# A change to a kernel

A Trainium2 kernel in raw Bass. Each change is traced through the code before it is run; then its result is given, and at the end why.

## The inputs

From the reference program:

~~~python
D_MODEL = 1024
BATCH = 1
SEQ = 512
DEPTH = 2
N_A_LAYERS = DEPTH // 2
N_B_LAYERS = DEPTH - N_A_LAYERS
M_EXPAND = 2
M_D_INNER = M_EXPAND * D_MODEL
M_HEADDIM = 64
M_HEADS = M_D_INNER // M_HEADDIM
M_GROUPS = 4
M_D_STATE = 128
M_D_CONV = 4
M_CHUNK = 128
M_CONV_DIM = M_D_INNER + 2 * M_GROUPS * M_D_STATE
M_IN_DIM = 2 * M_D_INNER + 2 * M_GROUPS * M_D_STATE + M_HEADS
SB_HEAD_DIM = 64
SB_HEADS = D_MODEL // SB_HEAD_DIM
SB_WIDTH = SB_HEADS * SB_HEAD_DIM
SB_BLOCK = 128
EPS = 1e-6
DEPTH_2 = 1
CHUNK = 64
PLE_DIM = 256
A_HEADS = 4
A_DK = 128
A_DV = 128
A_WIDTH = A_HEADS * A_DV
B_HEADS = 8
B_HD = 64
B_WIDTH = B_HEADS * B_HD
B_LEFT_CHUNKS = 8
B_BAND = (B_LEFT_CHUNKS + 1) * CHUNK
MAX_REL = 128
N_REL = 2 * MAX_REL + 1
D_FF = ((8 * D_MODEL // 3 + 255) // 256) * 256
IN_SIZES = (A_HEADS * A_DK, A_HEADS * A_DK, A_WIDTH, A_WIDTH,
            B_WIDTH, B_WIDTH, B_WIDTH,
            D_MODEL, D_MODEL)
D_IN = sum(IN_SIZES)
_drawn_inputs = setup_inputs
def setup_inputs(seed=0):
    out = dict(first_inputs(seed))
    for name, value in second_inputs(seed + 1).items():
        if name != "x":
            out[name + "_2"] = value
    return out
def setup_inputs(seed=0):
    import zlib
    import numpy as np
    out = dict(_drawn_inputs(seed))
    spreads = {}
    factors = {'ada_b': 4.221,
     'm_conv_b': 8.0,
     'm_d': 2.723,
     'm_norm_g': 3.727,
     'kv_ada_b': 8.0,
     'kv_norm_g': 7.299,
     'norm_mix_g_2': 7.525,
     'hgrn_onorm_g_2': 8.0,
     'attn_qnorm_g_2': 8.0,
     'attn_knorm_g_2': 8.0,
     'attn_rel_bias_2': 6.792,
     'norm_ffn_g_2': 7.11,
     'norm_ple_g_2': 64.0,
     'p_2': 3.873,
     'w_ple_gate_2': 5.779,
     'w_ple_proj_2': 3.864}
    for name, (base, spread) in spreads.items():
        noise = np.random.default_rng([zlib.crc32(name.encode()), seed]).standard_normal(out[name].shape)
        drawn = base * np.exp(spread * noise) if base else spread * noise
        out[name] = __import__('jax').numpy.asarray(drawn.astype(out[name].dtype))
    for name, factor in factors.items():
        out[name] = (out[name] * factor).astype(out[name].dtype)
    return out
~~~

## The kernel

This version passes the check below. Parts that the changes do not touch are left out, as marked.

~~~python
from contextlib import ExitStack
import numpy as np
import concourse.bass as bass
from concourse import mybir
F32 = mybir.dt.float32
F32R = mybir.dt.float32r
U8 = mybir.dt.uint8
ALU = mybir.AluOpType
ACT = mybir.ActivationFunctionType
AX = mybir.AxisListType.X
S = 512
D = 1024
EPS = 1e-6
# ... lines 14 to 19 stand in the diff
        plan.append((("m_in_w", 0, 8, ((4096 + 128 * g, 128), (4608 + 128 * g, 128))),
                     [("cv", 6 * g), ("cv", 6 * g + 1)]))
        for i in range(2):
            plan.append((_cols("m_in_w", 2048 + 512 * g + 256 * i, 256),
                         [("cv", 6 * g + 2 + 2 * i), ("cv", 6 * g + 3 + 2 * i)]))
# ... lines 25 to 28 left out
    for g in range(2, 4):
        for i in range(2):
            plan.append((_cols("m_out_w", 512 * i, 512, 4 * g, 4), [("out", 8 * g + 4 * i + j) for j in range(4)]))
    plan.append((_cols("w_ple_proj_2", 0, 1024, 0, 2), [("pp", n) for n in range(8)]))
    for i in range(4):
        plan.append((_cols("kv_w", 256 * i, 256), [("k", 2 * i), ("k", 2 * i + 1)]))
# ... lines 35 to 44 stand in the diff
        if kind in ("hi", "vb"):
            plan.append((_cols("w_in_2", 512 * (i // 2), 512, 4 * (i % 2), 4), [(kind, n) for n in range(3)] if i % 2 else []))
        else:
            plan.append((_cols("w_in_2", 256 * i, 256), [(kind, 2 * (i % 2)), (kind, 2 * (i % 2) + 1)]))
    for i in range(4):
        plan.append((_cols("w_in_2", 3584 + 256 * i, 256), [("ga", 2 * i), ("ga", 2 * i + 1)]))
# ... lines 51 to 62 left out
        for k0, kb in ((0, 8), (8, 8), (16, 6)):
# ... lines 64 to 80 left out
VOFF, VLEN = offsets(VEC)
COFF, CLEN = offsets(CON)
class Once:
    def __init__(self, e):
        self.e, self.made = e, {}
    def wait_ge(self, sem, value):
        if value > 0 and self.made.get(id(sem), 0) < value:
            self.made[id(sem)] = value
            self.e.wait_ge(sem, value)
class Own:
    def __init__(self, sem):
        self.sem, self.n = sem, 0
# ... lines 93 to 95 left out
def chain(*gens):
    for g in gens:
        yield from g
def run(gen):
    for _ in gen:
        pass
def weave(*gens):
    live = [[g, n, 0] for g, n in gens]
    while live:
        g = min(live, key=lambda x: x[2] / x[1])
        g[2] += 1
        try:
            next(g[0])
        except StopIteration:
            live.remove(g)
def pipelined(units, depth):
    units, live = list(units), []
# ... lines 113 to 122 left out
def take(gen, n):
    for _ in range(n):
        next(gen)
        yield
def idle(n):
    for _ in range(n):
        yield
# ... lines 130 to 142 left out
HH_AT, HL_AT = h_table()
# ... lines 144 to 147 left out
def program(nc, wstream, astream, tstream, crow, vec, con, masks, xT, pT, rbx, out, scratch, pscr):
    ctx = ExitStack()
    sbt = lambda n, shape, dt=F32, c=ctx: c.enter_context(nc.sbuf_tensor(n, shape, dt))
    sem = lambda n: ctx.enter_context(nc.semaphore(n))
# ... lines 152 to 157 left out
    cv = sbt("cv", [128, VLEN])
# ... lines 159 to 162 left out
    SRT = sbt("SRT", [128, 5, S])
    R, SQ = SRT[:, 0, :], SRT[:, 1, :]
    TT3 = SRT[:, 2:5, :]
    T = [TT3[:, i, :] for i in range(3)]
# ... lines 167 to 172 left out
    dense = [ctx.enter_context(nc.psum_tensor(f"bank{i}", [128, S], F32)) for i in range(3)]
    zz, tt = (ctx.enter_context(nc.psum_tensor(n, [128, 2, S], F32)) for n in ("zz", "tt"))
    aux = [zz[:, 0, :], zz[:, 1, :], tt[:, 0, :], tt[:, 1, :], ctx.enter_context(nc.psum_tensor("bank7", [128, S], F32))]
    phc = ExitStack()
    cbc = sbt("cbc", [128, 1024], F32, phc)
    ph = ExitStack()
# ... lines 179 to 181 left out
    ph = ExitStack()
# ... lines 183 to 199 left out
    WE = sbt("WE", [128, 3, 32], F32, ph)
    EL = sbt("EL", [128, 3, 32], F32, ph)
    dtk = sbt("dtk", [128, 4, 32], F32, ph)
# ... lines 203 to 223 stand in the diff
    WH = sbt("WH", [128, 8, S], F32R, ph)
    OA = [WH[:, 0:4, :], WH[:, 4:8, :]]
    phb = ExitStack()
    QB = sbt("QB", [128, 4, S], F32, phb)
    KB = sbt("KB", [128, 4, S], F32, phb)
# ... lines 229 to 233 left out
    HT = [sbt("HT0", [128, 4 * S], F32, ph2), sbt("HT1", [128, 2 * S], F32, ph2)]
# ... lines 235 to 245 left out
    ph3 = ExitStack()
# ... lines 247 to 251 left out
    ph3 = ExitStack()
# ... lines 253 to 258 left out
    ph = ExitStack()
# ... lines 260 to 263 left out
    ph = ExitStack()
# ... lines 265 to 268 left out
    ident, ones, bones = ccol("ident"), ccol("ones"), ccol("bones")
# ... lines 270 to 272 left out
    flat = lambda t: t.rearrange("p a b -> p (a b)")
# ... lines 274 to 276 left out
    l_slot = [sem(f"l_slot{i}") for i in range(8)]
    l_sc, l_ac = sem("l_sc"), sem("l_ac")
    l_bw = [sem("l_bw0"), sem("l_bw1")]
    l_pw, l_out = sem("l_pw"), sem("l_out")
    s_hi, s_lo, s_blk, s_part, s_hh = sem("s_hi"), sem("s_lo"), sem("s_blk"), sem("s_part"), sem("s_hh")
    s_hl = {"V": sem("s_hlv")}
    s_res = sem("s_res")
    s_sq, s_sqa, s_sum, s_rr, s_gain, s_xn = (sem(n) for n in ("s_sq", "s_sqa", "s_sum", "s_rr", "s_gain", "s_xn"))
    s_sc, s_sg, s_c, s_aw, s_am, s_ada, s_mv, s_cp, s_ct, s_cc, l_cr = (
        sem(n) for n in ("s_sc", "s_sg", "s_c", "s_aw", "s_am", "s_ada", "s_mv", "s_cp", "s_ct", "s_cc", "l_cr"))
    s_dtx, s_dte, s_dt, s_acm, s_tk, s_u0 = (
        sem(n) for n in ("s_dtx", "s_dte", "s_dt", "s_acm", "s_tk", "s_u0"))
    s_u, s_q, s_th, s_fin = (sem(n) for n in ("s_u", "s_q", "s_th", "s_fin"))
    s_tx, s_btp, s_cbp, s_ts, s_to, s_yd = (sem(n) for n in ("s_tx", "s_btp", "s_cbp", "s_ts", "s_to", "s_yd"))
# ... lines 291 to 297 stand in the diff
    s_rcm, s_rc = sem("s_rcm"), sem("s_rc")
    s_hfr, s_hgr, s_gar, s_gbr, s_fgr = (sem(n) for n in ("s_hfr", "s_hgr", "s_gar", "s_gbr", "s_fgr"))
    s_lbe, s_lb, s_hq, s_hs, s_hk, s_hgl, s_ad, s_grow, s_hi1, s_hg = (
        sem(n) for n in ("s_lbe", "s_lb", "s_hq", "s_hs", "s_hk", "s_hgl", "s_ad", "s_grow", "s_hi1", "s_hg"))
    s_off, s_ho, s_hoc, s_osq, s_osum, s_or, s_on, s_oah, s_oal = (
        sem(n) for n in ("s_off", "s_ho", "s_hoc", "s_osq", "s_osum", "s_or", "s_on", "s_oah", "s_oal"))
# ... lines 304 to 306 left out
        sem(n) for n in ("s_bq", "s_bs", "s_bm", "s_be", "s_bp", "s_btr", "s_bt2", "s_bv", "s_bo", "s_obh", "s_obl"))
    s_fg, s_fu, s_fh, s_fl, s_wbm, s_ppm, s_pp, s_pg, s_px = (
        sem(n) for n in ("s_fg", "s_fu", "s_fh", "s_fl", "s_wbm", "s_ppm", "s_pp", "s_pg", "s_px"))
    own_v, own_a = Own(sem("s_own_v")), Own(sem("s_own_a"))
    plan = weight_plan()
# ... lines 312 to 332 left out
    blk_done = lambda kind, idx: at[kind, idx] + 1
    bank_of = lambda kind, idx: dense[at[kind, idx] % 3]
    res_at = {("out", i): 2 * i + 2 for i in range(8)} | {("out", i): i + 1 for i in range(16, 32)}
    res_at |= {("so", i): 33 + i for i in range(8)} | {("wo", i): 41 + i for i in range(8)} | {("fd", i): 49 + i for i in range(8)}
    def bank_read(kind, idx):
        if kind in ("out", "so", "wo", "fd"):
# ... lines 339 to 354 stand in the diff
    conv_no = lambda hb: 6 * (hb // 10) + hb % 10
    conv_blk = lambda hb: (16 + 4 * (hb % 10) + hb // 10) if hb % 10 < 2 else 4 * (hb // 10) + hb % 10 - 2
    def conv_dst(hb):
# ... lines 358 to 361 left out
            return Cc[g % 2][:, :]
        if i < 6:
            return XS[g % 2][:, i - 2, :]
# ... lines 365 to 372 stand in the diff
    streams = lambda stage: {"so": (SH, SL), "wo": (WH, WL), "p": (PH, PL)}.get(stage, (HH, HL))
    xn_at = {s: 8 * n for n, s in enumerate(("in", "kv", "sb"))}
    conv_name = lambda hb: ("cv", 6 * (hb // 10) + hb % 10) if hb % 10 < 6 else ("z", 4 * (hb // 10) + hb % 10 - 6)
    l_mk = sem("l_mk")
    l_ow, l_or = sem("l_ow"), sem("l_or")
    s_hi4, s_lo4 = sem("s_hi4"), sem("s_lo4")
    value_chunk = chunk_of["v", 0] - 1
    token_chunk = lambda kind: chunk_of[kind, 0] - 1
# ... lines 381 to 390 stand in the diff
    s_zero = sem("s_zero")
    zeros = R
    blk = ctx.enter_context(nc.Block())
    @blk.sync
    def _(e):
        w = Once(e)
        def chunk(i):
            if i >= len(plan):
                return
            n = chunk_words(plan[i][0])
            src = wstream[starts[i]:starts[i] + 128 * n].rearrange("(p n) -> p n", p=128)
            w.wait_ge(s_hi, i - 1)
            w.wait_ge(s_lo, i - 1)
            e.dma_start(raw[:, i % 2, 0:n], src).then_inc(l_raw[i % 2], 16)
        def behind(kind, idx):
# ... lines 406 to 412 stand in the diff
        e.dma_start(X[:, :, :], xT).then_inc(l_x, 16)
        for i in range(8):
            ada_first(i)
# ... lines 416 to 419 left out
        e.dma_start(cbc[:, :], crow.partition_broadcast(128)).then_inc(l_cr, 16)
# ... lines 421 to 425 left out
        def ada_blocks(n0, n1, ahead, last):
            for h in range(n0, n1):
                yield from idle(3)
                if h + ahead < last:
                    ada_load(h + ahead)
                yield
# ... lines 432 to 450 left out
        e.dma_start(PR[:, :, :], pT).then_inc(l_x, 16)
        weave((chain(out_proj(2), out_proj(3)), 66), (ada_blocks(16, 24, 1, 24), 32))
        behind("pp", 0)
# ... lines 454 to 464 stand in the diff
                yield from idle(16 if i4 else 9)
# ... lines 466 to 476 stand in the diff
            for i in range(2):
                rows = scratch[8 * g + 4 * i:8 * g + 4 * i + 4, :].partition_broadcast(64)
                e.dma_start(four[64 * i:64 * i + 64, :, :], rows).then_inc(l_ac, 16)
        for kind in ("hq", "hf", "hi", "hg", "qb", "kb", "vb"):
# ... lines 481 to 491 left out
        e.dma_start(BW[0][:, :, :], rbx[0:2].rearrange("h p j -> p h j")).then_inc(l_bw[0], 16)
        def load_bias(n):
            if 0 < n < 4:
# ... lines 495 to 497 left out
                e.dma_start(BW[n % 2][:, :, :], rbx[2 * n:2 * n + 2].rearrange("h p j -> p h j")).then_inc(l_bw[n % 2], 16)
# ... lines 499 to 520 left out
        for i4 in range(4):
# ... lines 522 to 525 left out
        for i4 in range(4):
            for c in range(3):
                chunk(chunk_of["fd", 2 * i4] + c)
        for i4 in range(4):
            behind("pg", 2 * i4)
            for n in (2 * i4, 2 * i4 + 1):
                w.wait_ge(s_blk, blk_done("fd", 7))
                w.wait_ge(l_pw, 128)
                e.dma_start(PP[:, n, :], pscr[n]).then_inc(l_slot[n], 16)
# ... lines 535 to 540 left out
    def _(e):
        w = Once(e)
        def h_ready(stage):
            def ready(k):
                w.wait_ge(s_hh, HH_AT[stage, k])
                q, n = HL_AT[stage, k]
                w.wait_ge(s_hl[q], n)
# ... lines 548 to 553 left out
        def blocks(i, names, js, ncols, ready, hi, lo, kb0=0, first=True, last=True, in_parts=False):
            kb = plan[i][0][2]
# ... lines 556 to 584 left out
        def block(kind, idx, stage, j=None, ncols=256):
            yield from blocks(chunk_of[kind, idx], [(kind, idx)], (idx % 2 if j is None else j,), ncols,
                              h_ready(stage), *streams(stage))
        def both(kind, idx, stage, in_parts=False):
# ... lines 589 to 709 left out
        for n, src in ((0, dd), (1, ac)):
# ... lines 711 to 771 left out
        def tokens(kind):
            for part in range(2):
# ... lines 774 to 777 left out
                for tb in range(4):
                    o, ts = token_bank(kind, tb), slice(128 * tb, 128 * tb + 128)
                    if part == 0 and tb == 0:
                        w.wait_ge(s_rc, 1)
                        w.wait_ge(s_hi1, 1 if kind == "vb" else 0)
                    elif part == 0:
                        bank_free(kind, tb - 1)
                    for k in range(4):
                        kb = 4 * part + k
# ... lines 787 to 792 left out
                    if part == 1:
                        x.then_inc(s_blk if tb else s_ppm, 1)
                    yield
        def values():
            for g in range(2):
                for part in range(2):
# ... lines 799 to 802 left out
                    for tb in range(4):
                        o, ts = aux[tb], slice(128 * tb, 128 * tb + 128)
                        if part == 0:
                            w.wait_ge(s_pp, 8)
                            w.wait_ge(s_rr, SUM_AT["out"])
                            w.wait_ge(s_vt, 4 * g - 3 + tb if g else 0)
                        for k in range(4):
                            kb = 4 * part + k
# ... lines 811 to 821 left out
        values()
        def sb_proj():
# ... lines 824 to 837 stand in the diff
                    w.wait_ge(s_vt, 8)
# ... lines 839 to 877 stand in the diff
        first = both("hq", 0, "in2")
        run(take(first, 3))
        w.wait_ge(s_bk, 32)
        sum_of("so", aux[1], R, 13)
# ... lines 882 to 885 left out
        w.wait_ge(s_go, 8)
# ... lines 887 to 892 left out
        def hgrn():
            for x in range(32):
                lv, cs = x // 4, slice(128 * (x % 4), 128 * (x % 4) + 128)
                w.wait_ge(s_hq, 4)
                w.wait_ge(s_hk, 4)
                w.wait_ge(s_rr, SUM_AT["so"])
# ... lines 899 to 961 left out
        def band():
            for r in range(-1, 19):
# ... lines 964 to 973 left out
                for a in some(r + 1):
                    n, tb = divmod(a, 4)
                    hi = 128 * (tb + 1)
# ... lines 977 to 1037 left out
        for i4 in range(4):
# ... lines 1039 to 1049 left out
    def _(e):
# ... lines 1051 to 1067 left out
        def low(stage, k, src):
            w.wait_ge(s_hh, HH_AT[stage, k])
            hi, lo = streams(stage)
            e.tensor_tensor(lo[:, k, :], src, hi[:, k, :].bitcast(F32), ALU.subtract).then_inc(s_hl["V"], 1)
        def low_gained(stage, k, src, gain):
            w.wait_ge(s_hh, HH_AT[stage, k])
            hi, lo = streams(stage)
            e.scalar_tensor_tensor(lo[:, k, :], src, gain, hi[:, k, :].bitcast(F32), ALU.mult, ALU.subtract).then_inc(s_hl["V"], 1)
# ... lines 1076 to 1109 left out
        def behind(kind, idx):
            rest(chunk_of[kind, idx] + 1)
# ... lines 1112 to 1214 left out
        def ada_blocks(n0, n1):
            for h in range(n0, n1):
                yield from idle(3)
                ada_dot(h)
                yield
# ... lines 1220 to 1295 left out
        w.wait_ge(s_blk, blk_done("tk", 0))
# ... lines 1297 to 1301 left out
        e.tensor_tensor(flat(WE[:, :, :]), bank[:, 256:352], flat(atk[:, 0:3, :]), ALU.subtract).then_inc(s_we, 1)
        w.wait_ge(s_ct, 1)
        e.scalar_tensor_tensor(cbc[:, :], flat(E[1][:, :, :]), 1.0, cbc[:, :], ALU.add, ALU.mult).then_inc(s_cc, 1)
# ... lines 1305 to 1309 left out
        def residual(kind, idx, k, gate=None):
            i = res_at[kind, idx]
            w.wait_ge(s_blk, blk_done(kind, idx))
# ... lines 1313 to 1367 left out
        ada_bias(8, 24, "kv_ada_b", 0, 10)
        gain(G1[:, 8:16], vcol("kv_norm_g"), ada[:, 32:40], 5)
        w.wait_ge(s_rr, SUM_AT["out"])
# ... lines 1371 to 1384 stand in the diff
        ada_bias(24, 48, "ada_b", 24, 11)
        gain(G1[:, 16:24], cv[:, VOFF["norm_g"][0] + 8:VOFF["norm_g"][0] + 16], ada[:, 48:56], 6)
        for k in range(3):
            normed("sb", k, G1[:, 16:24])
        for k in range(8):
            low_shifted("sb", k, ada[:, 40:48])
# ... lines 1391 to 1428 stand in the diff
                    for j in range(2):
                        k = keep(a, 0, S)[:, j, last]
                        x = e.tensor_tensor_scan(k, k, diag[:, last], 0.0, ALU.mult, ALU.add)
                    x.then_inc(s_sc, 1)
                yield
# ... lines 1434 to 1451 stand in the diff
                behind("so", 0)
            residual("so", n, n, 56)
            if n % 2 == 0 and n > 0:
                behind("so", n)
# ... lines 1456 to 1468 left out
        for n in range(4):
            if n == 2:
                behind("hq", 2)
            w.wait_ge(s_blk, blk_done("hq", n))
            e.scalar_tensor_tensor(HQ[:, n, :], bank_of("hq", n)[:, :], 128 ** -0.5, R, ALU.mult, ALU.mult).then_inc(s_hq, 1)
        w.wait_ge(s_rcm, 1)
        e.tensor_copy(rcol[:, :], aux[4][:, 0:4]).then_inc(s_rc, 1)
        def forget(n):
# ... lines 1477 to 1479 left out
            e.tensor_scalar(HK[:, n, :], fs, -1.0, 1.0, ALU.mult, ALU.add).then_inc(s_hk, 1)
        for n in range(4):
            if n % 2:
                behind("hf", n)
            w.wait_ge(s_blk, blk_done("hf", n))
            e.tensor_tensor(HT[0][:, S * n:S * n + S], bank_of("hf", n)[:, :], R, ALU.mult).then_inc(s_hfr, 1)
# ... lines 1486 to 1488 left out
        def grow(lv, half):
# ... lines 1490 to 1497 left out
            tt = HT[(lv - 1) % 2][:, 0:8 * nb].rearrange("p (h b two) -> p h b two", h=4, two=2)
# ... lines 1499 to 1555 left out
        def heads_normed(g, half):
            src, gname = ((QB, "qn"), (KB, "kn"))[g]
# ... lines 1558 to 1612 left out
        def band():
            for r in range(-1, 19):
                for a in some(r):
                    n, tb = divmod(a, 4)
                    hi = 128 * (tb + 1)
# ... lines 1618 to 1629 left out
                for a in some(r - 1):
                    hi = 128 * (a % 4 + 1)
# ... lines 1632 to 1643 left out
        def branch_a():
            for n in range(8):
                low = rest_parts(chunk_of["ga", n] + 1, 2)
# ... lines 1647 to 1705 left out
            e.tensor_tensor(FL[:, n, :], T[n % 3][:, :], FH[:, n, :].bitcast(F32), ALU.subtract).then_inc(s_fl2["V"], 1)
# ... lines 1707 to 1760 left out
    def _(e):
# ... lines 1762 to 1774 left out
        def behind(kind, idx):
            high(chunk_of[kind, idx] + 1)
# ... lines 1777 to 1786 left out
        def square(src, dst, scale=1.0):
# ... lines 1788 to 1845 left out
        own(e.activation(dd, dd, ACT.Exp, scale=-1.0))
# ... lines 1847 to 1906 left out
        def ssd():
            for u in range(-1, 19):
# ... lines 1909 to 1935 left out
                if 0 < g < 4 and c == 2:
                    w.wait_ge(s_sum, SUM_AT[f"y{g - 1}"])
                    lnexp()
                    rsqrt(aux[1], 512, R).then_inc(s_rr, 1)
# ... lines 1940 to 1953 left out
        e.activation(flat(E[1][:, :, :]), cbc[:, :], ACT.Tanh, scale=0.5).then_inc(s_ct, 1)
# ... lines 1955 to 1957 left out
        e.activation(flat(EL[:, :, :]), bank_of("tk", 0)[:, 256:352], ACT.Exp).then_inc(s_wex, 1)
# ... lines 1959 to 1963 left out
        def out_proj(g):
            yield
            for n in range(8):
# ... lines 1967 to 1975 left out
                if n == 5 and g == 2:
                    w.wait_ge(s_sum, SUM_AT["y3"])
                    rsqrt(aux[1], 512, R).then_inc(s_rr, 1)
                    w.wait_ge(l_x, 32)
                    for k in range(2):
                        e.activation(PH[:, k, :], PR[:, k, :], ACT.Copy).then_inc(s_hh, 1)
# ... lines 1982 to 1995 left out
        for n in range(8):
            if n == 4:
                w.wait_ge(s_sum, SUM_AT["out"])
                w.wait_ge(s_res, 32)
                rsqrt(aux[0][:, :], D, R[:, :]).then_inc(s_rr, 1)
            w.wait_ge(s_ppm, n + 1)
            e.activation(PO[:, n, :], aux[1 + n % 4][:, :], ACT.Copy).then_inc(s_pp, 1)
# ... lines 2003 to 2008 left out
        sigmoids()
        for n in range(8):
# ... lines 2011 to 2017 stand in the diff
            e.activation(VT[:, tb, 512 * g:512 * g + 512], aux[tb], ACT.Copy).then_inc(s_vt, 1)
        for g in range(2):
# ... lines 2020 to 2023 left out
        for k in range(8):
# ... lines 2025 to 2030 left out
            high_shifted("sb", k, ada[:, 40:48])
            if k == 5:
                value(7)
            if k == 6:
# ... lines 2035 to 2092 stand in the diff
        w.wait_ge(s_gain, 7)
        for n in range(8):
            if n % 2 == 0:
                behind("so", n)
            w.wait_ge(s_res, 33 + n)
            m = 2 * n - 2
            if n > 0:
                w.wait_ge(s_sqa, SA_AT["so"] + m - 2)
            square(X[:, n, :], T[m % 3][:, :] if n else R, g2[:, n:n + 1])
            e.activation(HH[:, n, :], X[:, n, :], ACT.Copy, scale=G1[:, 24 + n:25 + n]).then_inc(s_hh, 1)
            if n > 0:
                w.wait_ge(s_sqa, SA_AT["so"] + m - 1)
# ... lines 2105 to 2108 left out
        e.activation(R, R, ACT.Exp, scale=-0.5).then_inc(s_rr, 1)
        behind("hq", 2)
        w.wait_ge(s_sum, SUM_AT["so"])
        rsqrt(aux[0][:, :], D, SQ).then_inc(s_rr, 1)
        for n in range(4):
            if n % 2 == 0:
                behind("hf", n)
            w.wait_ge(s_hfr, n + 1)
            fs = HT[0][:, S * n:S * n + S]
            e.activation(fs, fs, ACT.Sigmoid).then_inc(s_hs, 1)
        def hgrn():
            yield from idle(48)
            for f in range(6):
# ... lines 2122 to 2124 left out
                e.activation(OFF[f][:, :, :], quads(aux[f % 2][:, :]), ACT.Copy).then_inc(s_off, 1)
                yield
            for tb in range(4):
                w.wait_ge(s_ho, tb + 1)
                e.activation(HQ[:, :, 128 * tb:128 * tb + 128], quads(aux[tb % 2][:, :]), ACT.Copy).then_inc(s_hoc, 1)
                yield
            lnexp()
            for h in range(7):
# ... lines 2133 to 2140 left out
                for n in {5: (0, 1), 6: (2, 3)}.get(h, ()):
                    w.wait_ge(s_on, n + 1)
                    e.activation(OA[0][:, n, :], GG[:, n, :], ACT.Copy).then_inc(s_oah, 1)
# ... lines 2144 to 2151 left out
        def token_scaled(kind, tb, dst, done):
            w.wait_ge(s_rc, 1)
            if tb:
                w.wait_ge(s_blk, blk_done(kind, tb - 1))
            else:
                w.wait_ge(s_ppm, 17 if kind == "hi" else 18)
            e.activation(dst[:, tb, :], token_bank(kind, tb), ACT.Copy, scale=rcol[:, tb:tb + 1]).then_inc(done, 1)
        def gate_tanh(n):
            w.wait_ge(s_hgr, n + 1)
            w.wait_ge(s_hg, n - 2)
            e.activation(T[n % 3][:, :], GG[:, n, :], ACT.Tanh, scale=0.5).then_inc(s_tnh, 1)
# ... lines 2163 to 2213 left out
        def band():
            for r in range(-1, 19):
                for a in some(r):
                    hi = 128 * (a % 4 + 1)
# ... lines 2218 to 2223 left out
                for a in some(r - 2):
                    hi = 128 * (a % 4 + 1)
# ... lines 2226 to 2262 left out
        for i2 in range(2):
# ... lines 2264 to 2269 left out
            for n in range(4 * i2, 4 * i2 + 4):
                w.wait_ge(s_wbm, n + 1)
                e.activation(WH[:, n, :], SGA[:, n, :], ACT.Copy, scale=0.5).then_inc(s_hh, 1)
        fg = vcol("ffn_g")
        lnexp()
        for n in range(8):
# ... lines 2276 to 2279 left out
            e.activation(HH[:, n, :], X[:, n, :], ACT.Copy, scale=fg[:, n:n + 1]).then_inc(s_hh, 1)
        behind("fg", 0)
        w.wait_ge(s_sum, SUM_AT["wo"])
        rsqrt(aux[0][:, :], D, R[:, :]).then_inc(s_rr, 1)
        exptanh()
        for i11 in range(11):
            if i11 > 0:
                behind("fg", 2 * i11)
            for n in (2 * i11, 2 * i11 + 1):
# ... lines 2289 to 2291 left out
                e.activation(T[n % 3][:, :], pstage[n % 3][:, :], ACT.Tanh, scale=0.5).then_inc(s_tnh, 1)
            behind("fu", 2 * i11)
            for n in (2 * i11, 2 * i11 + 1):
                w.wait_ge(s_fu, n + 1)
                e.activation(FH[:, n, :], T[n % 3][:, :], ACT.Copy).then_inc(s_fh, 1)
# ... lines 2297 to 2299 left out
        for i4 in range(4):
            for c in range(0 if i4 else 1, 3):
                high(chunk_of["fd", 2 * i4] - 1 + c)
            for n in (2 * i4, 2 * i4 + 1):
                w.wait_ge(s_res, 49 + n)
                square_x("fd", n)
                e.activation(HH[:, n, :], X[:, n, :], ACT.Copy, scale=pg[:, n:n + 1]).then_inc(s_hh, 1)
        behind("pg", 0)
        w.wait_ge(s_sum, SUM_AT["fd"])
        rsqrt(aux[0][:, :], D, R[:, :]).then_inc(s_rr, 1)
        for n in range(8):
            if n % 2 == 0 and n > 0:
                behind("pg", n)
            for h, c in enumerate(tok_halves if n == 7 else [slice(0, S)]):
                w.wait_ge(s_pgr, n + h + 1)
                e.activation(T[n % 3][:, c], T[n % 3][:, c], ACT.Sigmoid).then_inc(s_pg, 1)
    @blk.gpsimd
    def _(e):
        w = Once(e)
        def add(sq, n, tile, acc=SQ):
            w.wait_ge(s_sq, sq)
            w.wait_ge(s_sqa, n - 1)
            e.tensor_tensor(acc, acc, tile, ALU.add).then_inc(s_sqa, 1)
# ... lines 2323 to 2346 left out
        for g in range(1, 4):
            weave((in_proj(g), 80), (take(chunks, 16), 16))
        run(chunks)
        run(chain(out_proj(2), out_proj(3)))
        for n in range(1, 8):
            for m, acc in ((2 * n - 2, R), (2 * n - 1, SQ)):
# ... lines 2353 to 2359 stand in the diff
                if r % 4 == 0 or r < 0:
                    load_bias((r + 4) // 4)
                yield from idle(3)
# ... lines 2363 to 2373 left out
        for i11 in range(11):
            n = 2 * i11 + 1
            w.wait_ge(s_fh, n + 1)
            e.tensor_tensor(FL[:, n, :], T[n % 3][:, :], FH[:, n, :].bitcast(F32), ALU.subtract).then_inc(s_fl2["G"], 1)
        for i4 in range(4):
# ... lines 2379 to 2384 left out
def constants():
    i = np.arange(128)
    s, t = i[:, None], i[None, :]
    ident = (s == t).astype(np.float32)
# ... lines 2389 to 2400 left out
    for (name, k0, kb, cols), _ in weight_plan():
# ... lines 2402 to 2437 left out
~~~

## The check

Each version is built for the chip and then run in the instruction-level simulator with its race detector on. The run must end, and the outputs must be finite and agree with the reference within bounds. A version can fail by a data race, a semaphore race, a deadlock, NaN or inf, wrong values, a read of memory that it has not written, or a refusal by the build. The simulator fills memory that was never written with NaN and refuses most reads of bytes that still belong to an earlier tile.

## Change 1, to the kernel above

~~~diff
--- before.py
+++ after.py
@@ -14,6 +14,9 @@
 NB = D // 128
 def _cols(name, c0, n, k0=0, kb=8):
     return (name, k0, kb, ((c0, n),))
+SB_CHUNKS = [("q", 0), ("q", 1), ("sz", 0), ("q", 2), ("sz", 1), ("q", 3), ("sz", 2), ("sz", 3)]
+GATED_AT = {3: (0,), 4: (1,), 6: (2,), 7: (3,), 10: (4,), 11: (5,), 12: (6,)}
+SB_BLOCKS = [(kind, 2 * i + j) for kind, i in SB_CHUNKS for j in range(2)][2:]
 def weight_plan():
     plan = [(("m_in_w", 0, 8, ((5120, 32), (0, 96))), [("dt", 0)])]
     for g in range(4):
@@ -35,10 +38,9 @@
     for i in range(2):
         plan.append((_cols("kv_w", 1024 + 512 * i, 512, 0, 4), []))
         plan.append((_cols("kv_w", 1024 + 512 * i, 512, 4, 4), [("v", 4 * i + j) for j in range(4)]))
-    for i in range(4):
-        plan.append((_cols("sb_in_w", 256 * i, 256), [("q", 2 * i), ("q", 2 * i + 1)]))
-    for i in range(4):
-        plan.append((_cols("sb_in_w", 1024 + 256 * i, 256), [("sz", 2 * i), ("sz", 2 * i + 1)]))
+    for kind, i in SB_CHUNKS:
+        c0 = 256 * i + (1024 if kind == "sz" else 0)
+        plan.append((_cols("sb_in_w", c0, 256), [(kind, 2 * i), (kind, 2 * i + 1)]))
     for i in range(4):
         plan.append((_cols("sb_out_w", 256 * i, 256), [("so", 2 * i), ("so", 2 * i + 1)]))
     for i, kind in enumerate(("hq", "hq", "hf", "hf", "hi", "hi", "hg", "hg", "qb", "qb", "kb", "kb", "vb", "vb")):
@@ -203,21 +205,23 @@
     atk = sbt("atk", [128, 4, 32], F32, ph)
     ph.close()
     ph = ExitStack()
-    KT = sbt("KT", [128, NB, S], F32, ph)
+    KS = sbt("KS", [128, NB, 2, S], F32R, ph)
+    SH, SL = KS[:, :, 0, :], KS[:, :, 1, :]
     VT = sbt("VT", [128, 4, D], F32, ph)
-    QT = sbt("QT", [128, NB, S], F32, ph)
-    OZ = sbt("OZ", [128, NB, S], F32, ph)
+    ph3 = ExitStack()
+    AD1 = sbt("AD1", [128, 4, 1024], F32, ph3)
+    ph3.close()
+    QD = sbt("QD", [128, 2, 2, 2, S], F32R, ph)
+    ph3 = ExitStack()
+    AD2 = sbt("AD2", [128, 3, 1024], F32, ph3)
+    ph3.close()
     ph3 = ExitStack()
     PR = sbt("PR", [128, 2, S], F32, ph3)
     PH, PL = (sbt(n, [128, 2, S], F32R, ph3) for n in ("PH", "PL"))
     PO = sbt("PO", [128, 8, S], F32, ph3)
     ph3.close()
-    W = sbt("W", [128, 14, S], F32, ph)
-    ph.close()
-    ph = ExitStack()
-    below = sbt("below", [128, 16, S], F32, ph)
-    SH = sbt("SH", [128, NB, S], F32R, ph)
-    SL = sbt("SL", [128, NB, S], F32R, ph)
+    TW = sbt("TW", [128, 2, 2560], F32, ph)
+    keeps = sbt("keeps", [128, 4, S + 1], F32, ph)
     ph.close()
     phc.close()
     ph = ExitStack()
@@ -291,7 +295,7 @@
     s_xd, s_cb, s_xw, s_m, s_tyo, s_st, s_dsk, s_y, s_yn = (
         sem(n) for n in ("s_xd", "s_cb", "s_xw", "s_m", "s_tyo", "s_st", "s_dsk", "s_y", "s_yn"))
     s_sel, s_we, s_wex, s_ee, s_bt, s_ea = (sem(n) for n in ("s_sel", "s_we", "s_wex", "s_ee", "s_bt", "s_ea"))
-    s_kt, s_vt, s_qt, s_sz = (sem(n) for n in ("s_kt", "s_vt", "s_qt", "s_sz"))
+    s_kqh, s_kql, s_vt, s_sz = (sem(n) for n in ("s_kqh", "s_kql", "s_vt", "s_sz"))
     s_tnh, s_qk, s_tr, s_av = (sem(n) for n in ("s_tnh", "s_qk", "s_tr", "s_av"))
     s_bk, s_ls, s_at, s_o, s_go = (sem(n) for n in ("s_bk", "s_ls", "s_at", "s_o", "s_go"))
     s_hk2, s_pgr = sem("s_hk2"), sem("s_pgr")
@@ -339,16 +343,15 @@
             return s_res, res_at[kind, idx]
         if kind == "z":
             return s_fin, 10 * (idx // 4) + 7 + idx % 4
-        of = {"dt": s_dtx, "cv": s_u, "tk": s_wex, "k": s_kt, "q": s_qt, "sz": s_sz, "hq": s_hq, "hf": s_hfr,
+        of = {"dt": s_dtx, "cv": s_u, "tk": s_wex, "k": s_kql, "q": s_kql, "sz": s_sz, "hq": s_hq, "hf": s_hfr,
               "hi": s_hi1, "hg": s_hgr, "qb": s_qb, "kb": s_qb, "vb": s_vb, "ga": s_gar, "wa": s_wa, "gb": s_gbr, "wb": s_wb,
               "fg": s_fgr, "fu": s_fu, "pg": s_pgr}
-        return of[kind], idx + 1 + (4 if kind == "kb" else 1 if kind in ("hi", "vb") else 0)
+        return of[kind], idx + 1 + (8 if kind == "q" else 4 if kind == "kb" else 1 if kind in ("hi", "vb") else 0)
     def ada_slot(h):
         if h < 24:
             return aslot[:, :], l_slot[0], 16 * (h + 2)
-        n = (h - 24) % 8
-        return (flat((QT, OZ)[n // 4][:, 2 * (n % 4):2 * (n % 4) + 2, :]), l_slot[n],
-                16 * ((h - 24) // 8 + (2 if n else 26)))
+        n = (h - 24) % 7
+        return (AD1[:, n, :] if n < 4 else AD2[:, n - 4, :], l_slot[n], 16 * ((h - 24) // 7 + (2 if n else 26)))
     seq = [(hb, w) for hb in range(40) for w in (("q", "h") if hb % 10 < 6 else ("h",))]
     t_of = {key: T[n % 3] for n, key in enumerate(seq)}
     t_free = {key: (seq[n - 3][0] + 1 if n > 2 else 0) for n, key in enumerate(seq)}
@@ -365,8 +368,11 @@
         return Y[:, 4 * g + i - 6, :]
     rows_of = lambda a: 3 - a % 4
     width = lambda a: 128 * (rows_of(a) + 1)
-    att = lambda a, hi: W[:, 2 * (a % 4):2 * (a % 4) + 2, 0:hi]
-    keeps = flat(W[:, 8:14, :])[:, 0:4 * (S + 1)].rearrange("p (a s) -> p a s", a=4)
+    att_at = (896, 1280, 2176, 1664)
+    att = lambda a: TW[:, :, att_at[rows_of(a)]:att_at[rows_of(a)] + width(a)]
+    turned_rows = lambda tb, n: TW[:, :, 128 * tb:128 * tb + 384 * n].rearrange("p j (b w) -> p j b w", w=384)[:, :, :, 0:128]
+    out_at = lambda n: (R, SQ, cbc[:, 0:512], cbc[:, 512:1024])[n % 4]
+    l_dup = l_bw
     keep = lambda a, c0, c1: keeps[:, 2 * (a % 2):2 * (a % 2) + 2, c0:c1]
     live = lambda *units: [a for a in units if 0 <= a < 32]
     some = lambda a: [a] if 0 <= a < 16 else []
@@ -381,10 +387,11 @@
     token_bank = lambda kind, tb: bank_of(kind, tb - 1)[:, :] if tb else aux[4][:, :]
     s_offp = sem("s_offp")
     s_fl2 = {"V": s_fl, "G": sem("s_flg")}
-    pp_at = lambda n: 16 * (5 if n else 29)
+    pp_at = lambda n: 16 * (30, 6, 6, 5, 5, 5, 5, 2)[n]
     tok_halves = [slice(0, 256), slice(256, 512)]
     heads = lambda t: t.rearrange("p (h d) -> p h d", h=8)
     quads = lambda t: t.rearrange("p (h t) -> p h t", h=4)
+    quads_of = lambda t: t.rearrange("p j (b c) -> p j b c", c=128)
     grown = lambda lv, half: 0 if lv < 0 else 17 if lv == 8 else 2 * lv + half + 1
     halves = lambda t: t.rearrange("p (a n) -> p a n", a=2)
     groups = lambda t: t.rearrange("p (s t) -> p s t", t=128)
@@ -406,7 +413,7 @@
             chunk(chunk_of[kind, idx] + 2)
         def ada_load(h):
             tile, landed, _ = ada_slot(h)
-            w.wait_ge(s_aw, h if h < 24 else 24 if h < 32 else h - 7)
+            w.wait_ge(s_aw, h if h < 24 else 24 if h < 31 else h - 6)
             e.dma_start(tile, tstream[h]).then_inc(landed, 16)
         def ada_first(i):
             e.dma_start(A[i][:, :], astream[i]).then_inc(l_slot[i], 16)
@@ -454,11 +461,13 @@
         w.wait_ge(s_hh, HH_AT["out3", 7])
         w.wait_ge(s_hl["V"], HL_AT["out3", 7][1])
         w.wait_ge(s_blk, blk_done("out", 31))
-        for h in range(24, 32):
+        for h in range(24, 28):
             ada_load(h)
         for n in range(8):
             w.wait_ge(s_pp, n + 1)
             e.dma_start(pscr[n], PO[:, n, :]).then_inc(l_pw, 16)
+        for h in range(28, 31):
+            ada_load(h)
         def kv_proj():
             for i4 in range(4):
                 behind("k", 2 * i4)
@@ -466,11 +475,21 @@
             for i4 in range(4):
                 chunk(value_chunk + i4 + 2)
                 yield from idle(4)
-        weave((kv_proj(), 76), (ada_blocks(24, 48, 8, 48), 96))
-        for kind in ("q", "sz", "so"):
-            for i4 in range(4):
-                behind(kind, 2 * i4)
-        w.wait_ge(s_av, 32)
+        weave((kv_proj(), 76), (ada_blocks(24, 48, 7, 48), 96))
+        def queries_doubled(n):
+            w.wait_ge(s_kql, 8 + n + 1)
+            for j in range(2):
+                o = 64 * j
+                e.dma_start(QD[64 - o:128 - o, n % 2, j, :, :].bitcast(F32),
+                            QD[o:o + 64, n % 2, j, :, :].bitcast(F32)).then_inc(l_dup[n % 2], 16)
+        behind("q", 0)
+        queries_doubled(0)
+        for n, (kind, i) in enumerate(SB_CHUNKS[1:]):
+            queries_doubled(n + 1)
+            behind(kind, 2 * i)
+        for i4 in range(4):
+            behind("so", 2 * i4)
+        w.wait_ge(s_av, 8)
         e.dma_start(flat(mk[:, :, :]), masks).then_inc(l_mk, 16)
         def factors_back(g):
             w.wait_ge(l_sc, 16 + 32 * (g + 1))
@@ -824,14 +843,11 @@
             run(both("q", 0, "sb"))
             yield
             yield
-            for n in range(2, 8):
-                yield from block("q", n, "sb")
-                yield
-            for n in range(8):
-                yield from block("sz", n, "sb")
+            for kind, n in SB_BLOCKS:
+                yield from block(kind, n, "sb")
                 yield
         def attention():
-            for r in range(-1, 36):
+            for r in range(-1, 34):
                 for a in live(r - 2):
                     w.wait_ge(s_ls, a + 1)
                     w.wait_ge(s_at, a)
@@ -839,39 +855,39 @@
                     for j in range(2):
                         for b in range(rows_of(a) + 1):
                             c = slice(128 * b, 128 * b + 128)
-                            x = e.transpose(tt[:, j, c], att(a, S)[:, j, c], ident)
+                            x = e.transpose(tt[:, j, c], att(a)[:, j, c], ident)
                     x.then_inc(s_tr, 1)
                 yield
                 yield
                 for a in live(r + 1):
                     n, hi = a // 4, width(a)
-                    w.wait_ge(s_qt, n + 1)
-                    w.wait_ge(s_kt, n + 1)
+                    w.wait_ge(l_dup[n % 2], 32 * (n // 2 + 1))
+                    w.wait_ge(s_kql, n + 1)
                     w.wait_ge(s_vt, 6)
                     w.wait_ge(s_bk, a)
                     for j in range(2):
-                        o = 64 * j
-                        x = e.matmul(zz[:, j, 0:hi], QT[o:o + 64, n, hi - 128:hi], KT[o:o + 64, n, 0:hi],
-                                     start=True, stop=True)
+                        e.matmul(zz[:, j, 0:hi], QD[:, n % 2, j, 0, hi - 128:hi], KS[:, n, j, 0:hi], start=True, stop=False)
+                        x = e.matmul(zz[:, j, 0:hi], QD[:, n % 2, j, 1, hi - 128:hi], KS[:, n, j, 0:hi], start=False, stop=True)
                     x.then_inc(s_qk, 1)
-                for a in live(r - 3):
-                    n, tb = a // 4, rows_of(a)
-                    w.wait_ge(s_at, a + 1)
-                    w.wait_ge(s_vt, 8)
-                    if a % 4 == 0:
+                for a in live(r - 2):
+                    if a % 4 == 3:
+                        n = a // 4
+                        w.wait_ge(s_at, a + 1)
+                        w.wait_ge(s_vt, 8)
                         w.wait_ge(s_o, n)
-                    for b in range(tb + 1):
-                        for j in range(2):
-                            h = 2 * n + j
-                            x = e.matmul(aux[4][64 * j:64 * j + 64, 128 * tb:128 * tb + 128], VT[:, b, 64 * h:64 * h + 64],
-                                         att(a, S)[:, j, 128 * b:128 * b + 128], start=(b == 0), stop=(b == tb))
-                    x.then_inc(s_av, 1)
+                        for b in range(4):
+                            for j in range(2):
+                                h = 2 * n + j
+                                x = e.matmul(aux[4][64 * j:64 * j + 64, 128 * b:512], VT[:, b, 64 * h:64 * h + 64],
+                                             TW[:, j, 512 * b:384 * b + 512], start=(b == 0), stop=(b == 3))
+                        x.then_inc(s_av, 1)
                 yield
         proj = sb_proj()
         next(proj)
         next(proj)
+        run(take(proj, 4))
         so_first = both("so", 0, "so")
-        weave((attention(), 111), (chain(proj, take(so_first, 6)), 120))
+        weave((attention(), 105), (chain(proj, take(so_first, 6)), 116))
         run(so_first)
         for n in range(2, 8):
             run(block("so", n, "so"))
@@ -1371,14 +1387,30 @@
         w.wait_ge(s_res, 32)
         norm_shifted("kv", G1[:, 8:16], ada[:, 24:32])
         behind("k", 0)
+        def key_low(n):
+            w.wait_ge(s_kqh, n + 1)
+            for j in range(2):
+                o = 64 * j
+                x = e.tensor_tensor(KS[64 - o:128 - o, n, j, :], bank_of("k", n)[o:o + 64, :],
+                                    KS[o:o + 64, n, j, :].bitcast(F32), ALU.subtract)
+            x.then_inc(s_kql, 1)
         def kv_proj():
             for i4 in range(4):
-                yield from idle(8 if i4 else 4)
+                yield from idle(4)
                 if i4 > 0:
+                    key_low(2 * i4 - 1)
+                    yield from idle(4)
                     behind("k", 2 * i4)
-                yield from idle(8 if i4 else 5)
+                yield from idle(5)
+                if i4 > 0:
+                    key_low(2 * i4)
+                    yield from idle(3)
+                else:
+                    key_low(0)
             for i4 in range(4):
                 yield from idle(2)
+                if i4 == 0:
+                    key_low(7)
                 rest(value_chunk + i4 + 1)
                 yield from idle(2)
         weave((kv_proj(), 76), (ada_blocks(24, 48), 96))
@@ -1391,38 +1423,47 @@
             if k < 5:
                 normed("sb", k + 3, G1[:, 16:24])
         behind("q", 0)
+        def query_low(n):
+            w.wait_ge(s_kqh, 8 + n + 1)
+            for j in range(2):
+                p = slice(64 * j, 64 * j + 64)
+                x = e.scalar_tensor_tensor(QD[p, n % 2, j, 1, :], bank_of("q", n)[p, :], 0.125,
+                                           QD[p, n % 2, j, 0, :].bitcast(F32), ALU.mult, ALU.subtract)
+            x.then_inc(s_kql, 1)
+        def gate(n):
+            w.wait_ge(s_tnh, n + 1)
+            w.wait_ge(s_blk, blk_done("sz", n))
+            e.scalar_tensor_tensor(T[n % 3], T[n % 3], 1.0, bank_of("sz", n)[:, :], ALU.add, ALU.mult).then_inc(s_sz, 1)
         def gate_att(n, src):
             if n < 7:
                 w.wait_ge(s_o, n + 1)
             else:
-                w.wait_ge(s_av, 32)
+                w.wait_ge(s_av, 8)
             w.wait_ge(s_sz, n + 1)
-            e.scalar_tensor_tensor(OZ[:, n, :], src, 0.5, OZ[:, n, :], ALU.mult, ALU.mult).then_inc(s_go, 1)
+            e.scalar_tensor_tensor(T[n % 3], src, 0.5, T[n % 3], ALU.mult, ALU.mult).then_inc(s_go, 1)
         def sb_proj():
+            query_low(0)
             yield
+            query_low(1)
             yield
-            for i4 in range(1, 4):
-                yield from idle(8)
-                behind("q", 2 * i4)
-                yield from idle(8)
-            for i4 in range(4):
-                yield from idle(8)
-                behind("sz", 2 * i4)
-                yield from idle(7)
-                for n in (2 * i4, 2 * i4 + 1):
-                    w.wait_ge(s_tnh, n + 1)
-                    e.scalar_tensor_tensor(OZ[:, n, :], T[n % 3][:, :], 1.0, bank_of("sz", n)[:, :],
-                                           ALU.add, ALU.mult).then_inc(s_sz, 1)
-                if i4 > 0:
-                    for n in (2 * i4 - 2, 2 * i4 - 1):
-                        low("so", n, OZ[:, n, :])
-                for n in (2 * i4, 2 * i4 + 1):
-                    if n < 7:
-                        gate_att(n, QT[:, n, :])
-                yield
+            for i, (kind, n) in enumerate(SB_BLOCKS):
+                if i % 2:
+                    behind(kind, n)
+                for k in range(8):
+                    if k == 6:
+                        for g in GATED_AT.get(i - 1, ()):
+                            low("so", g, T[g % 3])
+                    if k == 7:
+                        if kind == "q":
+                            query_low(n)
+                        else:
+                            gate(n)
+                        for g in GATED_AT.get(i, ()):
+                            gate_att(g, out_at(g))
+                    yield
         def attention():
             own(e.memset(keeps[:, :, S:S + 1], 0.0))
-            for r in range(-1, 36):
+            for r in range(-1, 34):
                 for a in live(r - 1):
                     last = slice(S - 1, S - width(a), -1)
                     w.wait_ge(s_bk, a + 1)
@@ -1434,18 +1475,18 @@
                 for a in live(r - 1):
                     hi = width(a)
                     w.wait_ge(s_sc, a + 1)
-                    e.tensor_tensor(att(a, hi), att(a, hi), keep(a, S - hi + 1, S + 1), ALU.mult).then_inc(s_ls, 1)
+                    e.tensor_tensor(att(a), att(a), keep(a, S - hi + 1, S + 1), ALU.mult).then_inc(s_ls, 1)
                 yield
                 yield
         proj = sb_proj()
         next(proj)
         next(proj)
         e.tensor_tensor(G1[:, 24:32], vcol("final_g"), vcol("mix_g"), ALU.mult).then_inc(s_gain, 1)
-        weave((attention(), 111), (proj, 120))
+        run(take(proj, 4))
+        weave((attention(), 105), (proj, 116))
         gate_att(7, aux[4][:, :])
-        low("so", 6, OZ[:, 6, :])
         w.wait_ge(s_go, 8)
-        low("so", 7, OZ[:, 7, :])
+        low("so", 7, T[1])
         w.wait_ge(s_gain, 7)
         for n in range(8):
             if n == 0:
@@ -2011,7 +2052,8 @@
             if n % 2 == 0 and n > 0:
                 behind("k", n)
             w.wait_ge(s_blk, blk_done("k", n))
-            e.activation(KT[:, n, :], bank_of("k", n)[:, :], ACT.Copy).then_inc(s_kt, 1)
+            e.activation(KS[0:64, n, 0, :], bank_of("k", n)[0:64, :], ACT.Copy)
+            e.activation(KS[64:128, n, 1, :], bank_of("k", n)[64:128, :], ACT.Copy).then_inc(s_kqh, 1)
         def value(idx):
             g, tb = divmod(idx, 4)
             w.wait_ge(s_ppm, 8 + idx + 1)
@@ -2035,58 +2077,72 @@
                 behind("q", 0)
         def query(n):
             w.wait_ge(s_blk, blk_done("q", n))
-            e.activation(QT[:, n, :], bank_of("q", n)[:, :], ACT.Copy, scale=0.125).then_inc(s_qt, 1)
+            w.wait_ge(s_qk, 4 * n - 4)
+            e.activation(QD[0:64, n % 2, 0, 0, :], bank_of("q", n)[0:64, :], ACT.Copy, scale=0.125)
+            e.activation(QD[64:128, n % 2, 1, 0, :], bank_of("q", n)[64:128, :], ACT.Copy, scale=0.125).then_inc(s_kqh, 1)
         def sb_proj():
             query(0)
             yield
             query(1)
             yield
-            for n in range(2, 8):
-                if n % 2 == 0:
-                    behind("q", n)
-                yield from idle(7)
-                query(n)
-                yield
-            for i4 in range(4):
-                behind("sz", 2 * i4)
-                yield from idle(15)
-                for n in (2 * i4, 2 * i4 + 1):
-                    w.wait_ge(s_blk, blk_done("sz", n))
-                    w.wait_ge(s_sz, n - 2)
-                    e.activation(T[n % 3][:, :], bank_of("sz", n)[:, :], ACT.Tanh, scale=0.5).then_inc(s_tnh, 1)
-                if i4 > 0:
-                    for n in (2 * i4 - 2, 2 * i4 - 1):
-                        so_high(n)
-                yield
+            for i, (kind, n) in enumerate(SB_BLOCKS):
+                if i % 2 == 0:
+                    behind(kind, n)
+                for k in range(8):
+                    if k == 3:
+                        for g in GATED_AT.get(i - 1, ()):
+                            so_high(g)
+                    if k == 7:
+                        if kind == "q":
+                            query(n)
+                        else:
+                            w.wait_ge(s_blk, blk_done("sz", n))
+                            if n > 2:
+                                w.wait_ge(s_hl["V"], HL_AT["so", n - 3][1])
+                            e.activation(T[n % 3], bank_of("sz", n)[:, :], ACT.Tanh, scale=0.5).then_inc(s_tnh, 1)
+                    yield
         def so_high(n):
             w.wait_ge(s_go, n + 1)
-            e.activation(SH[:, n, :], OZ[:, n, :], ACT.Copy).then_inc(s_hh, 1)
+            e.activation(SH[:, n, :], T[n % 3], ACT.Copy).then_inc(s_hh, 1)
+        def turned(a):
+            tb = rows_of(a)
+            w.wait_ge(s_tr, a + 1)
+            w.wait_ge(s_av, a // 4)
+            if tb == 3:
+                e.activation(turned_rows(3, 3), quads_of(tt[:, :, 0:384]), ACT.Copy)
+                e.activation(TW[:, :, 1536:1664], tt[:, :, 384:512], ACT.Copy).then_inc(s_at, 1)
+            else:
+                e.activation(turned_rows(tb, tb + 1), quads_of(tt[:, :, 0:width(a)]), ACT.Copy).then_inc(s_at, 1)
         def attention():
-            for r in range(-1, 36):
+            for r in range(-1, 34):
+                for a in live(r - 2):
+                    if a % 4 == 3:
+                        turned(a)
                 for a in live(r):
                     hi = width(a)
                     w.wait_ge(s_qk, a + 1)
                     w.wait_ge(s_ls, a - 1)
-                    w.wait_ge(s_av, a - 3)
+                    w.wait_ge(s_tr, a - 3)
                     e.activation(keep(a, S - hi, S), zz[:, :, 0:hi], ACT.Sigmoid, scale=-1.0)
-                    e.activation(att(a, hi), zz[:, :, 0:hi], ACT.Sigmoid).then_inc(s_bk, 1)
+                    e.activation(att(a), zz[:, :, 0:hi], ACT.Sigmoid).then_inc(s_bk, 1)
                 yield
                 for a in live(r - 2):
-                    hi = width(a)
-                    w.wait_ge(s_tr, a + 1)
-                    e.activation(att(a, hi), tt[:, :, 0:hi], ACT.Copy).then_inc(s_at, 1)
+                    if a % 4 < 3:
+                        turned(a)
                 yield
                 for a in live(r - 3):
                     if a % 4 == 3 and a < 31:
-                        w.wait_ge(s_av, a + 1)
-                        e.activation(QT[:, a // 4, :], aux[4][:, :], ACT.Copy).then_inc(s_o, 1)
+                        n = a // 4
+                        w.wait_ge(s_av, n + 1)
+                        w.wait_ge(s_go, n - 3)
+                        e.activation(out_at(n), aux[4][:, :], ACT.Copy).then_inc(s_o, 1)
                 yield
         proj = sb_proj()
         next(proj)
         next(proj)
         w.wait_ge(l_pw, 128)
-        weave((attention(), 111), (proj, 120))
-        so_high(6)
+        run(take(proj, 4))
+        weave((attention(), 105), (proj, 116))
         so_high(7)
         lnexp()
         w.wait_ge(s_sum, SUM_AT["out"])
@@ -2353,7 +2409,7 @@
                 add(SQ_AT["so"] + m + 3, SA_AT["so"] + m + 1, T[m % 3][:, :], acc)
         def load_bias(n):
             if n < 4:
-                w.wait_ge(l_bw[n % 2], 16 * (n // 2 + 1))
+                w.wait_ge(l_bw[n % 2], 128 + 16 * (n // 2 + 1))
                 e.memset(BW[n % 2][0:64, :, 448:512], -1e30).then_inc(s_bw, 1)
         def band():
             for r in range(-1, 19):
~~~

### Trace

1. Hunks in order.
- `SB_CHUNKS`, `GATED_AT` and `SB_BLOCKS` interleave the q and sz weight chunks; `weight_plan` follows that order.
- SBUF: KT, QT, OZ, W, `below` and the old SH, SL go. KS (SH, SL become views of it), QD, TW, `keeps`, AD1 and AD2 come.
- `s_kt`, `s_qt` become `s_kqh`, `s_kql`; `bank_read` is remapped.
- `ada_slot` uses 7 slots; `pp_at` changes; `l_dup = l_bw`.
- SP: loads 24..27, then 28..30 after `pscr`; `queries_doubled`; the mask load waits for `s_av` 8.
- PE: QK becomes two K=128 matmuls, AV one group per four units, 105/116 weave, `take(proj, 4)` first.
- DVE: `key_low`, `query_low`, `gate`, `gate_att` into T.
- ACT: split keys and queries, `turned`, a new proj schedule.
- GpSimd: `l_bw` threshold plus 128.

2. Space. New: KS 32768, VT 16384, QD 16384, TW 20480, keeps 4*513*4 = 8208, sum 94224 bytes. Old: KT, VT, QT, OZ at 16384 each plus W 28672, sum 94208. That is 16 bytes more. The removed `below` group held 32768 + 32768. The total against the limit cannot be formed from the printed lines, and growth is small.

3. Overlays. AD1 is 16384 bytes and lies on QD. AD2 is 12288 and lies on PR, PH, PL (4096 each). PO follows. Loads 28..30 come after the `pscr` stores are issued and after the `out3` and `s_blk` waits, so PR/PH/PL appear finished with; `w.wait_ge(s_blk, blk_done("out", 31))` stands ahead of them. The reader of `pp` sits before these blocks in the plan.

4. Semaphore totals. Slot 0 takes loads 24, 31, 38, 45: 25 + 4 = 29, so `pp_at(0)` at 30 is right. Slots 1 and 2 take four: 1 + 4 + 1 = 6. Slots 3..6 take three: 5. Slot 7 takes none: 2. All match the tuple. `l_dup[n % 2]` gains 2*16 per query and four queries per slot: 128, which matches `128 + 16 * (n // 2 + 1)`. Any `l_bw` waits that are left out are not judged.

5. Keys. ACT writes `KS[0:64, n, 0]` and `KS[64:128, n, 1]`, then `s_kqh`. `key_low` writes the other halves from the bank (PSUM, partition o) and KS (SBUF, partition o); one PSUM input only, which the Trainium skill allows on VectorE. QD holds the high part in 0:64 for j = 0, and the DMA copies it to 64:128; so hi·hi + hi·lo, then lo·hi + lo·lo. The arithmetic is consistent.

6. TW layout. Turned blocks: tb 0 at 0; tb 1 at 128, 512; tb 2 at 256, 640, 1024; tb 3 at 384, 768, 1152, 1536. AV reads for b: 0..512, 512..896, 1024..1280, 1536..1664, exactly these. The att regions are 896..1024, 1280..1536, 1664..2176, 2176..2560: disjoint. att(a) reuses a-4's region, and `w.wait_ge(s_tr, a - 3)` closes that. Turned blocks of group n wait for `s_av` n, the previous AV. The AV start at b = 0 covers all 512 columns, and later b accumulate on a subset with bits set. Layout holds.

7. Who frees a QD slot? `query(n)` writes slot n % 2, and new is `w.wait_ge(s_qk, 4 * n - 4)`. For n = 2 that is 4: units a = 0..3, the readers of query 0, must all have been multiplied. The guard is the right one against overwriting. Question: does ACT reach it too early in its own queue?

8. ACT's order up to that point. `next(proj)` twice runs query(0) and query(1). `run(take(proj, 4))` advances four yields, i = 0, k = 0..3. `SB_BLOCKS[0]` is ("q", 2), so query(2) is emitted at i = 0, k = 7, which is the fourth proj step inside `weave((attention(), 105), (proj, 116))`.

9. The weave by hand. Proj step p runs once (p-1)/116 is below t/105, with t the attention steps done. For p = 4: 3/116 = 0.0259; t = 2 gives 0.0190, t = 3 gives 0.0286. So t = 3 when query(2) is emitted. Three attention steps are exactly round r = -1, where `live(-1)` is empty. No sigmoid for any unit has been emitted on ACT before query(2).

10. What does `s_qk` need to reach 4? PE's unit a waits `w.wait_ge(s_bk, a)`. Unit 0 needs none, so `s_qk` becomes 1. Unit 1 needs `s_bk` 1, which only ACT's `e.activation(att(a), ...)...then_inc(s_bk, 1)` for a = 0 supplies, and that is emitted in round 0, after query(2). `s_qk` reaching 4 needs `s_bk` 3, so ACT's units 0, 1 and 2 must come first.

11. Can an escape exist? `Once` drops only waits with a value of 0 or less or already made: query(0) gives -4, query(1) gives 0, so query(2)'s wait of 4 is really emitted. Waits on one engine's stream are taken in order; the Trainium skill gives ScalarE a strict FIFO, so the sigmoid of unit 0 cannot pass the blocked query(2). `s_qk` must be 0 at the phase start, since ACT's unit 0 uses `w.wait_ge(s_qk, a + 1)` with 1 as the mark of the first product. No other printed line raises it. The cycle is ACT query(2) → PE unit 3 → PE unit 1 → ACT unit 0 → after query(2).

12. Later places of the same kind. query(3) needs 8, at p = 12: 11/116 gives t = 10, only units 0..2 done, while 8 needs `s_bk` 7. query(4) needs 12, at p = 36: t = 32, units up to 9, `s_bk` 10, while unit 11 needs 11. So it is not a lone slip at the first trip, and starting the four steps later would not lift it: query(2) would still have to follow unit 2's sigmoid at t = 10.

13. Remaining places. `gate(n)` reuses T[n % 3] after the `s_hl` wait on so n-3; `out_at(n)` waits for `s_go` n-3; cbc and R, SQ as output staging depend on unprinted users and are not reached. SP's `queries_doubled(2)` waits for `s_kql` 11, which depends on the blocked query(2), so SP stops as well.

14. Weighing. Nothing found ahead of the attention phase produces a fault in the printed lines. The wait cycle in steps 8 to 11 holds on every schedule, because both engine streams are in order. The forecast is that ACT stops at query(2), PE at the second QK unit, and the run never ends.

Verdict before the run: it deadlocks (chance of passing: 4 in 100).

### Result

The version deadlocked.

~~~text
DeadlockException: Deadlock detected!
simulate(): machine quiescent with 50 timeline(s) still parked — deadlock:
  core 0 I-11908: parked on SemWait { wait: SyncWait { sync_type: semaphore, id: 179, ant_name: Some("s_qk"), wait_mode: sem_ge_imm, wait_value: Some(4), wait_reg: None }, receive_overhead_ns: 8 }
  core 0 I-12965: parked on SemWait { wait: SyncWait { sync_type: semaphore, id: 126, ant_name: Some("s_sq"), wait_mode: sem_ge_imm, wait_value: Some(35), wait_reg: None }, receive_overhead_ns: 8 }
  core 0 I-304: parked on SemWait { wait: SyncWait { sync_type: semaphore, id: 175, ant_name: Some("s_kql"), wait_mode: sem_ge_imm, wait_value: Some(11), wait_reg: None }, receive_overhead_ns: 0 }
[cut]
~~~

## Trying a fix

Steps 7 to 12 found it: the message's `s_qk` 4 is ACT's wait in query(2), and `s_kql` 11 is SP's `queries_doubled(2)` behind it. The repair must emit each query after unit 4n-6's sigmoid and before unit 4n's, for all six.

~~~diff
--- before.py
+++ after.py
@@ -15,5 +15,5 @@
 def _cols(name, c0, n, k0=0, kb=8):
     return (name, k0, kb, ((c0, n),))
-SB_CHUNKS = [("q", 0), ("q", 1), ("sz", 0), ("q", 2), ("sz", 1), ("q", 3), ("sz", 2), ("sz", 3)]
+SB_CHUNKS = [("q", 0), ("sz", 0), ("q", 1), ("sz", 1), ("q", 2), ("q", 3), ("sz", 2), ("sz", 3)]
 GATED_AT = {3: (0,), 4: (1,), 6: (2,), 7: (3,), 10: (4,), 11: (5,), 12: (6,)}
 SB_BLOCKS = [(kind, 2 * i + j) for kind, i in SB_CHUNKS for j in range(2)][2:]
@@ -886,5 +886,4 @@
         next(proj)
         next(proj)
-        run(take(proj, 4))
         so_first = both("so", 0, "so")
         weave((attention(), 105), (chain(proj, take(so_first, 6)), 116))
@@ -1483,5 +1482,4 @@
         next(proj)
         e.tensor_tensor(G1[:, 24:32], vcol("final_g"), vcol("mix_g"), ALU.mult).then_inc(s_gain, 1)
-        run(take(proj, 4))
         weave((attention(), 105), (proj, 116))
         gate_att(7, aux[4][:, :])
@@ -2142,5 +2140,4 @@
         next(proj)
         w.wait_ge(l_pw, 128)
-        run(take(proj, 4))
         weave((attention(), 105), (proj, 116))
         so_high(7)
~~~

Queries 2 to 7 now come after 21, 29, 50, 58, 65 and 72 attention steps; they need at least 10, 22, 34, 46, 58 and 70. Without the four early steps, `so_high(3)` and `so_high(6)` also follow their output copies, at 61 and 97 against 60 and 96. Space and counts stay. The margins are narrow, query(4) comes shortly before its deadline, and left-out chunk code or a later race may still fail. Chance of passing: 70 in 100.

The patched version passed the check.

The run confirms that the reordered `SB_CHUNKS` and the removed early steps together end the deadlock; the patched version was not run on a chip. The patch cures the fault and keeps the two-slot QD. It gives up the four projection steps ahead of attention and projects the later queries later. That those steps also upset `so_high(3)` and `so_high(6)` rests on the count alone, since no run tested their removal by itself.

## Why change 1 failed

The deciding rule, in-order issue within an engine, comes from the Trainium skill (ScalarE is strict FIFO); the cycle comes from the code. A chip would hang too.

The original kernel kept all eight queries in QT, so `query` had no wait on the products, and its place in ACT's order could not close this cycle.

The trace in hindsight. The forecast was right; steps 8 to 12 decided it, and the recount agrees (t = 3 at p = 4, t = 10 at 12, t = 32 at 36).

Step 3 is false in "The reader of `pp` sits before these blocks in the plan": the `("pp", n)` entry follows the `("out", …)` entries, so the `out` 31 wait does not show PH and PL read. Loads 28 to 30 follow `w.wait_ge(s_pp, n + 1)` up to 8, which covers those reads.

Step 13 did not count the gates. In the failing version `so_high(3)` falls at p = 64, after 58 attention steps, while the output copy it depends on through `gate_att(3)` is ACT's step 60. That would be one more cycle behind those of steps 8 to 12; no run showed it.

The message confirms step 13's stop of SP. The patched version passed with the same allocations and overlays, so the space of step 2 fits, and no fault came from the unprinted users of steps 4 and 13.

To carry over. When a full buffer becomes a two-slot ring and its refill gains a wait on the consumer, work out the emission order and check, for every refill, that each instruction of the refilling engine which the awaited uses need, directly or through another engine, is emitted before that wait.
